# A change to a kernel

A Trainium2 kernel in raw Bass. Each change is traced through the code before it is run; then its result is given, and at the end why.

## The inputs

From the reference program:

~~~python
D_MODEL = 1024
BATCH = 1
SEQ = 256
DEPTH = 1
POOL_WINDOWS = (2, 4, 8, 16)
POOL_GROUPS = 4
POOL_GROUP_DIM = 128
POOL_WIDTH = POOL_GROUPS * POOL_GROUP_DIM
SB_HEADS = 8
SB_HEAD_DIM = 64
SB_WIDTH = SB_HEADS * SB_HEAD_DIM
Q_BLOCK = 128
IN_COLS = POOL_WIDTH + 3 * SB_WIDTH + 2 * D_MODEL
N_EXPERTS = 32
TOP_K = 4
D_EXPERT = D_MODEL
SWIGLU_LIMIT = 7.0
SWIGLU_ALPHA = 1.702
EXPERT_BLOCK = 256
EPS = 1e-6
kernel_name = "hybrid_pool_stickbreaking_moe_block"
_drawn_inputs = setup_inputs
def setup_inputs(seed: int = 0) -> dict:
    key = jax.random.key(seed)
    ks = jax.random.split(key, 20)
    f32 = jnp.float32
    nrm = lambda k, shape, fan_in: jax.random.normal(k, shape, f32) * (fan_in ** -0.5)
    L = DEPTH
    return {
        "x": jax.random.normal(ks[0], (BATCH, SEQ, D_MODEL), f32),
        "norm1_g": 1.0 + 0.05 * jax.random.normal(ks[1], (L, D_MODEL), f32),
        "w_in": nrm(ks[2], (L, D_MODEL, IN_COLS), D_MODEL),
        "q_norm_g": 1.0 + 0.05 * jax.random.normal(ks[3], (L, SB_HEAD_DIM), f32),
        "k_norm_g": 1.0 + 0.05 * jax.random.normal(ks[4], (L, SB_HEAD_DIM), f32),
        "w_pool_grp": nrm(ks[5], (L, POOL_GROUPS, POOL_GROUP_DIM, POOL_GROUP_DIM), POOL_GROUP_DIM),
        "pool_scale": 1.0 + 0.1 * jax.random.normal(ks[6], (L, POOL_WIDTH), f32),
        "w_pool_up": nrm(ks[7], (L, POOL_WIDTH, D_MODEL), POOL_WIDTH),
        "w_attn_up": nrm(ks[8], (L, SB_WIDTH, D_MODEL), SB_WIDTH),
        "w_out": nrm(ks[9], (L, D_MODEL, D_MODEL), D_MODEL),
        "norm2_g": 1.0 + 0.05 * jax.random.normal(ks[10], (L, D_MODEL), f32),
        "w_router": nrm(ks[11], (L, D_MODEL, N_EXPERTS), D_MODEL),
        "b_router": 0.01 * jax.random.normal(ks[12], (L, N_EXPERTS), f32),
        "w_gate_up": nrm(ks[13], (L, N_EXPERTS, D_MODEL, 2 * D_EXPERT), D_MODEL),
        "b_gate_up": 0.01 * jax.random.normal(ks[14], (L, N_EXPERTS, 2 * D_EXPERT), f32),
        "w_down": nrm(ks[15], (L, N_EXPERTS, D_EXPERT, D_MODEL), D_EXPERT),
        "b_down": 0.01 * jax.random.normal(ks[16], (L, N_EXPERTS, D_MODEL), f32),
    }
def setup_inputs(seed=0):
    import zlib
    import numpy as np
    out = dict(_drawn_inputs(seed))
    spreads = {}
    factors = {'b_router': 3.474, 'b_gate_up': 8.0, 'b_down': 8.0, 'q_norm_g': 3.04}
    for name, (base, spread) in spreads.items():
        noise = np.random.default_rng([zlib.crc32(name.encode()), seed]).standard_normal(out[name].shape)
        drawn = base * np.exp(spread * noise) if base else spread * noise
        out[name] = __import__('jax').numpy.asarray(drawn.astype(out[name].dtype))
    for name, factor in factors.items():
        out[name] = (out[name] * factor).astype(out[name].dtype)
    return out
~~~

## The kernel

This version passes the check below. Parts that the changes do not touch are left out, as marked.

~~~python
from contextlib import ExitStack
import concourse.bass as bass
from concourse import mybir
P = 128
ALU = mybir.AluOpType
ACT = mybir.ActivationFunctionType
F32 = mybir.dt.float32
F32R = mybir.dt.float32r
BF16 = mybir.dt.bfloat16
I32 = mybir.dt.int32
U32 = mybir.dt.uint32
AX_X = mybir.AxisListType.X
WINDOWS = (2, 4, 8, 16)
# ... lines 14 to 16 left out
EPS = 1e-6
FAR = 1000.0
MASKED = -1.0e30
def hybrid_block_kernel(nc, x, norm1_g, w_in, q_norm_g, k_norm_g, w_pool_grp, pool_scale, w_pool_up,
                        w_attn_up, w_out, norm2_g, w_router, b_router, w_gate_up, b_gate_up, w_down,
                        b_down, out):
    D = x.shape[2]
    S = x.shape[1]
    T = S // P
    KD = D // P
    E = w_router.shape[2]
    HD = q_norm_g.shape[1]
    HEADS = w_attn_up.shape[1] // HD
    PAIRS = HEADS // 2
    G = len(WINDOWS)
    BLK = 512
    FH = D // 2
    SLOTS = 64
    MAX_OVER = S * TOP_K // SLOTS
    ITEMS = E + MAX_OVER
    COLS = ITEMS + 2
# ... lines 38 to 40 left out
    PAD = max(WINDOWS)
# ... lines 42 to 45 left out
    w_in_b = w_in[0].rearrange("(k p) (b n) -> b p k n", p=P, n=BLK)
    with ExitStack() as ctx:
        def sb(name, shape, dt=F32):
            return ctx.enter_context(nc.sbuf_tensor(name, shape, dt))
        def sem(name):
            return ctx.enter_context(nc.semaphore(name))
# ... lines 52 to 60 left out
        ident = sb("ident", [P, P])
# ... lines 62 to 64 left out
        cols = sb("cols", [P, 24])
# ... lines 66 to 68 left out
        tiny = sb("tiny", [P, 48])
# ... lines 70 to 74 left out
        def carve(area, lo, *dims, dt=F32):
            n = 1
            for d in dims:
                n *= d
            words = n if dt in (F32, I32, U32) else n // 2
            v = area[:, lo:lo + words]
            if dt != F32:
                v = v.bitcast(dt)
            if len(dims) == 2:
                v = v.rearrange("p (a b) -> p a b", b=dims[1])
            if len(dims) == 3:
                v = v.rearrange("p (a b c) -> p a b c", b=dims[1], c=dims[2])
            return v
        NRAW, NHI, BW = 5, 2, KD * BLK
        HW = BW // 2
        HI_AT, PR_AT = 6, 5
        def buffer(name, at, dt):
            return nc.alloc_sbuf_tensor_at(name, [P, BW], dt, offset=ring_at + at * BW * 4)
        raw = [buffer(f"raw{j}", j, F32) for j in range(NRAW)]
        w_lo = [buffer(f"w_lo{j}", j, F32R) for j in range(NRAW)]
        w_hi = [buffer(f"w_hi{j}", HI_AT + j, F32R) for j in range(NHI)]
        mix_in = nc.alloc_sbuf_tensor_at("mix_in", [P, 2, 2, PAIRS, S], F32R, offset=ring_at + PR_AT * BW * 4)
        act_in = nc.alloc_sbuf_tensor_at("act_in", [P, 2, KD, S], F32R, offset=scratch_at)
        w_hi_f = [w[:].bitcast(F32) for w in w_hi]
        mix_f = mix_in[:].rearrange("p a b c n -> p (a b) (c n)").bitcast(F32)
        scratch = down_ring[:].rearrange("p a b c -> p (a b c)")
        x_sb = carve(area_x, 0, T, D)
        x_again = gate_ring[:, 4:8, 0:FH]
        out_sb = gate_ring[:, 4:8, FH:2 * FH]
# ... lines 104 to 114 stand in the diff
        uT = carve(area_m, 0, G, UW)
        rows = carve(area_m, 0, P)
        mid_part = carve(area_m, 0, 2 * D, dt=BF16)[0:E]
        qn = carve(area_m, 1088, T, BLK)
        kn = carve(area_m, 2176, T, BLK)
        sumA = carve(area_m, 1088, G, UW)
        sumB = carve(area_m, 2176, G, UW)
        gate_p = carve(area_m, 1088, KD, S)
        vn = carve(area_m, 3264, T, BLK)
        qT = carve(area_m, 4288, PAIRS, S)
        stage_up = carve(area_m, 3264, 2 * D)[0:E]
        attn_prob = carve(area_m, 5312, 2, 384)
        gate_a = carve(area_m, 5312, KD, S)
        grp_w = carve(area_m, 6336, G, P)
        from_key = carve(area_m, 6848, P)
        minus = carve(area_m, 6976, P)
        ident_bf = carve(area_m, 7104, P, dt=BF16)
        mask_bf = carve(area_m, 7168, P, dt=BF16)
        inv_count = carve(area_m, 7232, G, PAD)
        parts = carve(area_m, 0, T, 3 * D, dt=BF16)
# ... lines 135 to 170 left out
        bank = [ctx.enter_context(nc.psum_tensor(f"bank{i}", [P, 512], F32)) for i in range(8)]
        acc, (glu_b, lin_b, y_b, t_b) = bank[0:4], bank[4:8]
        s_x = [sem(f"x_loaded{t}") for t in range(T)]
        s_small, s_rw = sem("small_loaded"), sem("gains_loaded")
        s_bias = sem("biases_loaded")
        BLOCKS = ["q", "k", "v", "u", "gp0", "gp1", "pool_up", "ga0", "ga1", "attn_up", "out0", "out1"]
        s_load = [[sem(f"raw{j}_half{h}_loaded") for h in range(2)] for j in range(NRAW)]
        s_hi, s_lo = sem("first_parts_done"), sem("rests_done")
        s_unit, s_ev, s_ga = sem("unit_done"), sem("unit_evacuated"), sem("attn_gate_ready")
        s_sigp, s_half, s_mf, s_mhi = sem("pool_gate_ready"), sem("mix_hi"), sem("merged_sum"), sem("merged_hi")
        s_const = sem("constants_done")
        s_pool = sem("pool_order")
# ... lines 183 to 189 stand in the diff
        s_kz0 = sem("kz_zeroed")
        s_dT = sem("pool_diff_ready")
        s_z, s_ln, s_sp = sem("scores_done"), sem("ln_done"), sem("softplus_done")
        s_acc, s_prob, s_o = sem("logprob_done"), sem("prob_done"), sem("attn_done")
        s_oh, s_oT, s_mrg = sem("attnT_hi"), sem("attnT_ready"), sem("merged_ready")
        s_wo, s_x1 = sem("out_proj_done"), sem("x1_ready")
# ... lines 196 to 221 left out
        block = ctx.enter_context(nc.Block())
        col_of = {"u": 0, "q": 1, "k": 2, "v": 3, "gp0": 4, "gp1": 5, "ga0": 6, "ga1": 7}
        ROW_G1, ROW_G2, ROW_PS, ROW_Q, ROW_K = 0, KD, 2 * KD, 2 * KD + G, 2 * KD + G + 1
        NROWS = ROW_K + 1
        UNITS = [("u", 0), ("u", 1), ("gp0", 0), ("gp0", 1), ("mix", 0), ("mix", 1), ("gp1", 0), ("gp1", 1)] \
            + [("pool_up", j) for j in range(4)] + [("ga0", 0), ("ga0", 1), ("ga1", 0), ("ga1", 1)] \
# ... lines 228 to 233 stand in the diff
                return (s_first, b - 6) if h == 0 else (s_wo, 2 * b - 18)
            unit = UNITS.index((BLOCKS[b], 0))
            if BLOCKS[b] in ("pool_up", "attn_up"):
                return s_unit, unit + 2 * h + 2
            return s_unit, unit + h + 1
        BOTH, ONE, TWO = slice(0, 2), slice(0, 1), slice(1, 2)
        HI_OF = {0: (4, BOTH), 3: (5, ONE), 5: (5, TWO), 6: (6, BOTH), 8: (7, BOTH), 12: (8, BOTH), 14: (9, BOTH),
                 15: (10, ONE), 16: (10, TWO)}
# ... lines 242 to 255 stand in the diff
            return 2 * (h // 2 % 3) + h % 2
        SLOT = ((4, 5, 6, 7, 8, 9, 10, 11), (0, 1, 12, 13, 2, 3, 14, 15))
        @block.sync
        def _(sp):
            for t in range(T):
                sp.dma_start(x_sb[:, t], x_t[:, t]).then_inc(s_x[t], 16)
            def load_block(b):
                n = BLOCKS[b]
                if n in col_of:
                    src = w_in_b[col_of[n]]
                elif n.startswith("out"):
                    src = w_out[0].rearrange("(k p) (b n) -> b p k n", p=P, n=BLK)[int(n[3])]
                else:
                    src = {"pool_up": w_pool_up, "attn_up": w_attn_up}[n][0].rearrange("(k p) n -> p k n", p=P)
                cn = src.shape[2] // 2
                for h in range(2):
                    if b >= NRAW:
# ... lines 273 to 282 stand in the diff
            sp.dma_start(router_w[:], w_router[0].rearrange("(k p) e -> p k e", p=P)).then_inc(s_small, 16)
            sp.dma_start(router_b[:], b_router[0:1, :].to_broadcast([P, E])).then_inc(s_small, 16)
            with nc.allow_non_contiguous_dma(reason="one gain per partition and chunk, 4 KB in all"):
                sp.dma_start(pair_gain[:].rearrange("p (c j) -> p c j", j=2),
                             norm2_g[0].rearrange("(c p j) -> p c j", p=P, j=2)).then_inc(s_g2, 16)
            for b in range(NRAW, len(BLOCKS)):
                if b == 10:
                    sp.wait_ge(s_o, HEADS)
                    sp.dma_start(stage_up, b_gate_up[0]).then_inc(s_bias, 16)
                    sp.dma_start(stage_down, b_down[0]).then_inc(s_bias, 16)
                load_block(b)
# ... lines 294 to 353 left out
            before = sp.value_load(item_table[0:1, COLS + 1:COLS + 2], min_val=E // 2 - 2, max_val=ITEMS // 2 - 2)
# ... lines 355 to 383 left out
        def _(pool):
            order = [0]
            def link(ins):
                order[0] += 1
                ins.then_inc(s_pool, 1)
                pool.wait_ge(s_pool, order[0])
            consts = [0]
            def const(ins):
                consts[0] += 1
                ins.then_inc(s_const, 1)
                pool.wait_ge(s_const, consts[0])
# ... lines 395 to 402 left out
            pool.wait_ge(s_mean, 1)
            power(tiny[:, 4:6], tiny[:, 2:4], T).then_inc(s_rstd, 1)
            pool.wait_ge(s_rstd, 1)
# ... lines 406 to 422 left out
            pool.wait_ge(s_xT, 1)
            nc.gpsimd.memset(kz, 0.0).then_inc(s_kz0, 1)
            pool.wait_ge(s_kz0, 1)
            for n in range(2):
                pool.wait_ge(s_mean, 2 + n)
                power(tiny[:, 16 + 16 * n:32 + 16 * n], tiny[:, 16 + 16 * n:32 + 16 * n], 2 * HEADS) \
                    .then_inc(s_rstd, 1)
                pool.wait_ge(s_rstd, 2 + n)
            pool.wait_ge(s_mean, 4)
            power(tiny[:, 4:5], tiny[:, 2:3], 1).then_inc(s_rstd, 1)
            pool.wait_ge(s_rstd, 4)
# ... lines 434 to 442 left out
            pool.wait_ge(s_mean, 5)
            power(tiny[:, 5:6], tiny[:, 3:4], 1).then_inc(s_rstd, 1)
            pool.wait_ge(s_rstd, 5)
            pool.wait_ge(s_p1, T + 1)
            QW = D // 4
            for q in range(4):
                nc.gpsimd.tensor_tensor(parts[:, 0, 2 * D + q * QW:2 * D + (q + 1) * QW],
                                        rest[:, 0, q * QW:(q + 1) * QW],
                                        parts[:, 0, D + q * QW:D + (q + 1) * QW], ALU.subtract).then_inc(s_parts, 1)
            pool.wait_ge(s_parts, 4)
# ... lines 453 to 458 stand in the diff
            for t in range(T):
                act.wait_ge(s_x[t], 16)
                last = nc.scalar.activation(hT.rearrange("p a b -> p (a b)")[:, t * D:(t + 1) * D], x_sb[:, t],
                                            ACT.Square, accum_out=tiny[:, t:t + 1])
            last.then_inc(s_sumsq, 1)
            def split(b, which=slice(0, None)):
                for lo, n, _ in pieces(b)[which]:
# ... lines 466 to 484 stand in the diff
                    act.wait_ge(s_proj, 1 + 2 * n + t)
                    if n:
# ... lines 487 to 495 stand in the diff
                    for h in (2 * (t - 1), 2 * (t - 1) + 1):
                        act.wait_ge(s_acc, h + 1)
                        if h >= 2:
                            act.wait_ge(s_o, h - 1)
                        nc.scalar.activation(attn_prob[:, h % 2], bank[head_bank(h)][:, 0:384], ACT.Exp) \
                            .then_inc(s_prob, 1)
                if 0 <= t < PAIRS:
                    for h in (2 * t, 2 * t + 1):
# ... lines 504 to 506 left out
                        nc.scalar.activation(soft[:, h % 2], bank[head_bank(h)][:, 0:384], ACT.Abs).then_inc(s_act, 1)
                        act.wait_ge(s_act, 2 * h + 1)
                        nc.scalar.activation(soft[:, h % 2], soft[:, h % 2], ACT.Exp, scale=-1.0).then_inc(s_act, 1)
# ... lines 510 to 512 left out
                if 0 <= t - 2 < PAIRS:
                    for h in (2 * (t - 2), 2 * (t - 2) + 1):
                        act.wait_ge(s_o, h + 1)
                        r = slice(h % 2 * HD, (h % 2 + 1) * HD)
                        nc.scalar.activation(mix_in[r, 1, 0, h // 2, :], bank[head_bank(h)][r, 0:S], ACT.Copy) \
                            .then_inc(s_oh, 1)
                if n == 8:
                    act.wait_ge(s_ev, 8)
                    nc.scalar.activation(gate_p.rearrange("p a b -> p (a b)"), gate_p.rearrange("p a b -> p (a b)"),
                                         ACT.Sigmoid).then_inc(s_sigp, 1)
                if n in HI_OF:
                    split(*HI_OF[n])
                if name == "mix":
                    act.wait_ge(s_unit, n + 1)
                    for g in (2 * j, 2 * j + 1):
# ... lines 528 to 537 stand in the diff
                        .then_inc(s_mhi, 1)
            split(11)
            for t in range(T):
                act.wait_ge(s_x1, t + 1)
                nc.scalar.activation(gate_p.rearrange("p a b -> p (a b)")[:, t * D:(t + 1) * D], x1[:, t], ACT.Square,
                                     accum_out=tiny[:, t:t + 1]) \
                    .then_inc(s_sumsq, 1)
                act.wait_ge(s_hnT, t + 1)
                for k in range(KD // 2, KD):
                    nc.scalar.activation(hT[:, k, t * P:(t + 1) * P], bank[5 + 2 * t][:, (k % 4) * P:(k % 4 + 1) * P],
                                         ACT.Copy, scale=cols[:, ROW_G2 + k:ROW_G2 + k + 1]).then_inc(s_hT3, 1)
                act.wait_ge(s_rstd, 4 + t)
                nc.scalar.activation(parts[:, t, 0:D], x1[:, t], ACT.Copy, scale=tiny[:, 4 + t:5 + t]) \
                    .then_inc(s_p1, 1)
            for t in range(T):
                act.wait_ge(s_rest, t + 1)
                nc.scalar.activation(parts[:, t, D:2 * D], rest[:, t], ACT.Copy).then_inc(s_p1, 1)
            act.wait_ge(s_soft, 1)
            nc.scalar.activation(r_p, r_p, ACT.Exp).then_inc(s_softe, 1)
            def pair(i, first=False):
                for half in range(2):
                    act.wait_ge(s_glu, 2 * i + (half + 1))
                    nc.scalar.activation(sig, glu, ACT.Sigmoid, scale=ALPHA).then_inc(s_sig, 1)
# ... lines 561 to 572 left out
            nc.scalar.activation(o_T, t_b[0:E, :].rearrange("p (a n) -> p a n", n=P), ACT.Copy).then_inc(s_oTT, 1)
# ... lines 574 to 580 left out
            nc.scalar.activation(sig, glu, ACT.Sigmoid, scale=ALPHA).then_inc(s_sig, 1)
# ... lines 582 to 587 left out
            nc.scalar.activation(sig, glu, ACT.Sigmoid, scale=ALPHA).then_inc(s_sig, 1)
            act.wait_ge(s_du, n1 * NDOWN)
            nc.scalar.activation(y_even, y_b[:], ACT.Copy).then_inc(s_yeven, 1)
            act.wait_ge(s_du, (2 * final + 2) * NDOWN)
            nc.scalar.activation(y_odd, lin_b[:], ACT.Copy).then_inc(s_yodd, 1)
        @block.vector
        def _(dve):
            order = [0]
            def link(ins):
                order[0] += 1
                ins.then_inc(s_dve, 1)
                dve.wait_ge(s_dve, order[0])
            def tt(o, a, b, op):
                return nc.vector.tensor_tensor(o, a, b, op)
            def mean(n, view, width):
                nc.vector.tensor_scalar(view[0], view[1], 1.0 / width, EPS, ALU.mult, ALU.add).then_inc(s_mean, 1)
            for g, w in enumerate(WINDOWS):
                for t in range(PAD):
                    if t < w:
                        nc.vector.memset(inv_count[:, g, t:t + 1], 1.0 / (t + 1))
# ... lines 608 to 619 stand in the diff
            def split(b, which=slice(0, None)):
                for lo, n, number in pieces(b)[which]:
# ... lines 622 to 645 stand in the diff
                       bank[PROJ[n] + t][:].rearrange("p (h d) -> p h d", d=HD),
                       v[:, t * HEADS:(t + 1) * HEADS].unsqueeze(2).to_broadcast([P, HEADS, HD]), ALU.mult) \
                        .then_inc(s_qkn, 1)
                if n == 0:
                    split(2)
            for b in range(2):
                dve.wait_ge(s_tr, 1)
                nc.vector.tensor_scalar(qT[:, 2 * b:2 * b + 2, :], bank[TR[0] + b][:].rearrange("p (a n) -> p a n", n=S),
                                        cols[:, ROW_Q:ROW_Q + 1], float(HD) ** -0.5, ALU.mult, ALU.mult) \
                    .then_inc(s_qk, 1)
            split(3, ONE)
            dve.wait_ge(s_tr, 2)
            dve.wait_ge(s_kz0, 1)
            kz_v = kz.rearrange("p (a h) n -> p a h n", h=2)
            for b in range(2):
                for half in range(2):
                    r = slice(half * HD, (half + 1) * HD)
                    nc.vector.tensor_scalar(kz_v[r, 2 * b:2 * b + 2, half, :],
                                            bank[TR[1] + b][r, :].rearrange("p (a n) -> p a n", n=S),
                                            cols[r, ROW_K:ROW_K + 1], None, ALU.mult).then_inc(s_qk, 1)
# ... lines 666 to 671 left out
            def second_half(stage, dst):
                mid = mid_part[:, 0:stage.shape[1]]
                link(nc.vector.tensor_copy(mid, stage))
                link(tt(stage, stage, mid, ALU.subtract))
                link(nc.vector.tensor_copy(dst[E:2 * E, :], mid))
                link(nc.vector.tensor_copy(dst[2 * E:3 * E, :], stage))
            for n, (name, j) in enumerate(UNITS):
                t = STEP.get(n, -1)
                if 0 <= t < PAIRS:
                    for h in (2 * t, 2 * t + 1):
# ... lines 682 to 684 left out
                        nc.vector.scalar_tensor_tensor(out=spos[:, h % 2], in0=bank[head_bank(h)][:, 0:384],
                                                       scalar=0.0, in1=soft[:, h % 2], op0=ALU.max,
                                                       op1=ALU.add).then_inc(s_sp, 1)
                if 0 <= t - 2 < PAIRS:
                    for h in (2 * (t - 2), 2 * (t - 2) + 1):
                        dve.wait_ge(s_oh, h + 1)
                        r = slice(h % 2 * HD, (h % 2 + 1) * HD)
# ... lines 692 to 700 stand in the diff
                        for level in range(G):
                            dst = (sumA, sumB)[level % 2]
                            step = 1 << level
                            link(tt(dst[:, level:, PAD:], src[:, level:, PAD:], src[:, level:, PAD - step:UW - step],
                                    ALU.add))
                            src = dst
                        for g, w in enumerate(WINDOWS):
                            s = (sumA, sumB)[g % 2][:, g]
                            link(tt(s[:, 0:PAD], s[:, PAD:2 * PAD], inv_count[:, g, :], ALU.mult))
                            nc.vector.scalar_tensor_tensor(out=uT[:, g, 2 * PAD:], in0=s[:, 2 * PAD:], scalar=1.0 / w,
                                                           in1=uT[:, g, 2 * PAD:], op0=ALU.mult, op1=ALU.subtract)
                            link(tt(uT[:, g, PAD:2 * PAD], s[:, 0:PAD], uT[:, g, PAD:2 * PAD], ALU.subtract))
                        nc.vector.memset(tiny[:, 7:8], 0.0).then_inc(s_dT, 1)
# ... lines 714 to 720 stand in the diff
                        last = nc.vector.scalar_tensor_tensor(
                            out=mix_in[:, 0, 1, g, :], in0=both[:, g % 2], scalar=cols[:, ROW_PS + g:ROW_PS + g + 1],
                            in1=mix_f[:, 0, g * S:(g + 1) * S], op0=ALU.mult, op1=ALU.subtract)
                    last.then_inc(s_ev, 1)
                elif name == "pool_up":
                    dve.wait_ge(s_sigp, 1)
# ... lines 727 to 744 stand in the diff
                    tt(act_in[:, 1, 2 * j:2 * j + 2, :], m, carve(act_f[:, 0, :], 2 * j * S, 2, S), ALU.subtract) \
                        .then_inc(s_mrg, 1)
                if n in LO_OF:
                    split(*LO_OF[n])
            split(10, TWO)
            split(11)
            second_half(stage_up, bias_up)
            nc.vector.memset(tiny[:, 7:8], 0.0).then_inc(s_bready, 1)
            def add_x(n, t):
                dve.wait_ge(s_wo, 2 * n + t + 1)
                return tt(x1[:, t, n * FH:(n + 1) * FH], acc[2 * t + n][:], x_sb[:, t, n * FH:(n + 1) * FH], ALU.add)
            def mean_square(t):
                dve.wait_ge(s_sumsq, 6 + t)
                mean(3 + t, (tiny[:, 2 + t:3 + t], tiny[:, t:t + 1]), D)
            def router_in(t):
                dve.wait_ge(s_hnT, t + 1)
                tt(hT[:, 0:KD // 2, t * P:(t + 1) * P], bank[4 + 2 * t][:].rearrange("p (a n) -> p a n", n=P),
                   cols[:, ROW_G2:ROW_G2 + KD // 2].unsqueeze(2).to_broadcast([P, KD // 2, P]), ALU.mult) \
# ... lines 763 to 768 left out
            def top(t):
                dve.wait_ge(s_lg, t + 1)
                dve.wait_ge(s_rstd, 4 + t)
# ... lines 772 to 788 left out
            dve.wait_ge(s_const, N_CONST)
# ... lines 790 to 793 left out
            with nc.allow_low_precision(reason="sums of four zeros and ones, at most one of them a one"):
                nc.vector.tensor_reduce(r_sel, eq4.rearrange("p t r e -> p t e r"), AX_X, ALU.add).then_inc(s_sel, 1)
            tt(r_p, r_top, r_top[:, :, 0:1].to_broadcast([P, T, 8]), ALU.subtract).then_inc(s_soft, 1)
# ... lines 797 to 803 left out
            def places(at):
                tt(place_bf.rearrange("p t (j s) -> p t j s", s=SLOTS),
                   iota64[:].unsqueeze(1).unsqueeze(1).to_broadcast([P, T, 2, SLOTS]),
                   pos_item[:, :, at].unsqueeze(3).to_broadcast([P, T, 2, SLOTS]), ALU.is_equal).then_inc(s_onehot, 1)
            def gated(at):
                tt(place_g.rearrange("p t (j s) -> p t j s", s=SLOTS),
                   place_bf.rearrange("p t (j s) -> p t j s", s=SLOTS),
                   gate_item[:, :, at].unsqueeze(3).to_broadcast([P, T, 2, SLOTS]), ALU.mult).then_inc(s_place, 1)
# ... lines 812 to 814 left out
            def evacuate_gather(r):
                src = (t_b, y_b)[r][:].rearrange("p (a n) -> p a n", n=P)
                g = pair_gain[:, 4 * r:4 * r + 4].unsqueeze(2).to_broadcast([P, 4, P])
                tt(hT_items[:, 4 * r:4 * r + 4, :], src, g, ALU.mult).then_inc(s_gev, 1)
            places(slice(0, 2))
            nc.vector.memset(tiny[:, 7:8], 0.0).then_inc(s_sr, 1)
            dve.wait_ge(s_p1, 2 * T)
            tt(parts[:, 1, 2 * D:3 * D], rest[:, 1], parts[:, 1, D:2 * D], ALU.subtract).then_inc(s_parts_b, 1)
# ... lines 823 to 871 left out
            nc.vector.tensor_scalar(item_table[0:1, E:ITEMS], row, -1.0 / SLOTS, None, ALU.mult).then_inc(s_ids, 1)
            def pair(i, span):
                for half in range(2):
# ... lines 875 to 880 left out
                    nc.vector.scalar_tensor_tensor(out=lin, in0=lin, scalar=1.0, in1=glu, op0=ALU.add,
                                                   op1=ALU.mult).then_inc(s_dve2, 1)
# ... lines 883 to 887 left out
                    tt(lin, lin, sig, ALU.mult).then_inc(s_actr, 1)
# ... lines 889 to 912 left out
            for half in range(2):
# ... lines 914 to 921 left out
                nc.vector.scalar_tensor_tensor(out=lin, in0=lin, scalar=1.0, in1=glu, op0=ALU.add,
                                               op1=ALU.mult).then_inc(s_dve2, 1)
                dve.wait_ge(s_dve2, n1)
                dve.wait_ge(s_sig, n1)
                tt(lin, lin, sig, ALU.mult).then_inc(s_actr, 1)
# ... lines 927 to 929 left out
            for t in range(T):
                dve.wait_ge(s_again, 16 * T)
                for n in range(2):
                    dve.wait_ge(s_sum, t + 1)
                    tt(out_sb[:, 2 * t + n], acc[2 * t + n][:], x_again[:, 2 * t + n], ALU.add).then_inc(s_outv, 1)
        @block.tensor
        def _(pe):
# ... lines 937 to 969 stand in the diff
                if between:
# ... lines 971 to 986 stand in the diff
            def transposed(src, b, count):
                pe.wait_ge(s_qkn, count)
                for a in range(PAIRS):
                    for t in range(T):
                        last = nc.tensor.transpose(
# ... lines 992 to 999 stand in the diff
            pe.wait_ge(s_qk, 6)
            pe.wait_ge(s_vn, T)
            for n, (name, j) in enumerate(UNITS):
                t = STEP.get(n, -1)
                if 0 <= t - 2 < PAIRS:
                    pe.wait_ge(s_prob, 2 * (t - 2) + 2)
                    for key in range(T):
                        for half in range(2):
                            h = 2 * (t - 2) + half
                            o = bank[head_bank(h)][half * HD:(half + 1) * HD, :]
                            last = mm(o[:, key * P:S], vn[:, key, h * HD:(h + 1) * HD],
                                      attn_prob[:, half, key * S:(key + 1) * S - key * P], key == 0)
                            if key == T - 1:
                                last.then_inc(s_o, 1)
                if 0 <= t - 1 < PAIRS:
                    for h in (2 * (t - 1), 2 * (t - 1) + 1):
                        pe.wait_ge(s_sp, h + 1)
                        o, s = bank[head_bank(h)], spos[:, h % 2]
                        mm(o[:, 0:S + P], from_key, s, False)
                        mm(o[:, P:S], minus, s[:, S:S + P], False).then_inc(s_acc, 1)
                if 0 <= t < PAIRS:
                    if t >= 3:
                        pe.wait_ge(s_oT, 2 * (t - 3) + 2)
                    for h in (2 * t, 2 * t + 1):
# ... lines 1024 to 1027 left out
                        mm(o[:, S:S + P], ident_bf, mask_bf, False).then_inc(s_z, 1)
# ... lines 1029 to 1031 left out
                for half in range(2):
# ... lines 1033 to 1040 left out
                    if name in ("pool_up", "attn_up"):
                        which = name == "attn_up"
                        if j == 0 and half == 0:
                            pe.wait_ge(s_oT, HEADS) if which else unit_wait(pe, 5)
# ... lines 1045 to 1055 left out
                last.then_inc(s_unit, 1)
# ... lines 1057 to 1073 left out
            for t in range(T):
                for h in range(2):
# ... lines 1076 to 1080 left out
                    if t == 1 and h == 0:
                        last.then_inc(s_first, 1)
# ... lines 1083 to 1089 left out
            pe.wait_ge(s_const, N_CONST)
            mm(lin_b[:, 0:E], below_bf[:], r_sel[:, 0], True)
            mm(lin_b[:, E:2 * E], ones_bf[:], r_sel[:, 0], False)
            mm(lin_b[:, E:2 * E], below_bf[:], r_sel[:, 1], False).then_inc(s_cnt, 1)
            def gather(r, third=None):
                o = (t_b, y_b)[r]
                first = True
                for t in range(T):
                    for part in range(3):
                        if third and part == 2:
                            third(t)
                        for k in range(4 * r, 4 * r + 4):
                            lo = part * D + k // 2 * 2 * P
# ... lines 1103 to 1127 left out
            def blocks_before():
                pe.wait_ge(s_tabv, 1)
                mm(y_b[0:1, 128:129], o_neg[:, 0:1], o_cnt[:, 0:1], False)
                mm(y_b[0:E, 64:64 + MAX_OVER], below_bf[0:E, 0:E], o_cbf, False).then_inc(s_tab, 1)
            def over_items():
# ... lines 1133 to 1140 left out
                mm(y_b[0:1, 192:192 + MAX_OVER], o_neg[:, 0:1], o_sel[:, 1], False).then_inc(s_tab, 1)
# ... lines 1142 to 1145 left out
            def pair(i, after):
                for half in range(2):
# ... lines 1148 to 1154 left out
                    for c in range(2):
                        for b, m in ((glu_b, 0), (lin_b, 1)):
                            lo = m * D + c * FH
                            mm(b[c * SLOTS:(c + 1) * SLOTS, :], sel_item[:, half, :], bias_up[:, lo:lo + FH], True)
                    for k in range(KD):
# ... lines 1160 to 1164 left out
                        for b, m in ((glu_b, 0), (lin_b, 1)):
                            for c in range(2):
                                lo = m * D + c * FH
# ... lines 1168 to 1191 left out
                    for c in range(FH // P):
                        lo = c // 2 * 2 * P
# ... lines 1194 to 1221 left out
            def gate_up(half, n0, ks):
                for k in ks:
# ... lines 1224 to 1228 left out
                    for b, m in ((glu_b, 0), (lin_b, 1)):
                        for c in range(2):
                            lo = m * D + c * FH
# ... lines 1232 to 1238 left out
            def act_transposed(n1):
                pe.wait_ge(s_actr, n1)
                for c in range(FH // P):
                    lo = c // 2 * 2 * P
# ... lines 1243 to 1319 left out
~~~

## The check

Each version is built for the chip and then run in the instruction-level simulator with its race detector on. The run must end, and the outputs must be finite and agree with the reference within bounds. A version can fail by a data race, a semaphore race, a deadlock, NaN or inf, wrong values, a read of memory that it has not written, or a refusal by the build. The simulator fills memory that was never written with NaN and refuses most reads of bytes that still belong to an earlier tile.

## Change 1, to the kernel above

~~~diff
--- before.py
+++ after.py
@@ -104,11 +104,12 @@
         act_f = act_in[:].rearrange("p a k n -> p a (k n)").bitcast(F32)
         hT = carve(scratch, 0, KD, S)
         kz = carve(scratch, 4096, HEADS, S)
-        xn = carve(scratch, 4096, T, D)
         x1 = carve(scratch, 4096, T, D)
         squares = carve(scratch, 6144, 2, BLK)
         soft = carve(scratch, 6144, 2, 384)
         spos = carve(scratch, 6912, 2, 384)
+        rstd_rows = carve(scratch, 7680, S)
+        rstd_diag = carve(scratch, 7936, S)
         stage_down = carve(scratch, 6144, D)[0:E]
         rest = carve(scratch, 2048, T, D)
         UW = PAD + S
@@ -183,7 +184,9 @@
         s_dve, s_dve2 = sem("dve_order"), sem("dve_loop_order")
         s_act = sem("act_order")
         s_sumsq, s_mean, s_rstd = sem("sumsq_done"), sem("mean_done"), sem("rstd_done")
-        s_xn, s_xT, s_hTh, s_hT = sem("xn_ready"), sem("x_transposed"), sem("hT_hi"), sem("hT_ready")
+        s_xT, s_hTh, s_hT = sem("x_transposed"), sem("xT_hi"), sem("xT_ready")
+        s_block0, s_diag, s_spread, s_spreadv = (sem("first_block_loaded"), sem("rstd_on_diagonal"), sem("rstd_spread"),
+                                                 sem("rstd_rows_ready"))
         s_rows, s_cols = sem("rows_transposed"), sem("cols_ready")
         s_proj, s_first = sem("projected"), sem("first_half_projected")
         s_qkn, s_vn, s_tr, s_qk = sem("qk_normed"), sem("v_ready"), sem("qk_transposed"), sem("qk_ready")
@@ -228,6 +231,8 @@
             + [("attn_up", j) for j in range(4)]
         STEP = {0: 0, 1: 1, 2: 2, 3: 3, 6: 4, 7: 5}
         def used(b, h):
+            if b == 0:
+                return s_proj, 2
             if BLOCKS[b] in ("q", "k", "v"):
                 return (s_first, b + 1) if h == 0 else (s_proj, 2 * b + 2)
             if BLOCKS[b] in ("out0", "out1"):
@@ -242,14 +247,12 @@
         LO_OF = {0: (4, BOTH), 3: (5, ONE), 5: (5, TWO), 6: (6, BOTH), 9: (7, ONE), 10: (7, TWO), 12: (8, BOTH),
                  14: (9, BOTH), 15: (10, ONE)}
         def pieces(b):
-            n = 4 if b == 0 else 2
-            before = 0 if b == 0 else 4 + 2 * (b - 1)
-            return [(i * BW // n, BW // n, before + i + 1) for i in range(n)]
+            if b == 0:
+                return [(0, BLK, 1), (BLK, BLK, 2)] + [(2 * i * BLK, 2 * BLK, 2 + i) for i in range(1, KD // 2)]
+            before = 1 + KD // 2 + 2 * (b - 1)
+            return [(i * HW, HW, before + i + 1) for i in range(2)]
         def unit_wait(eng, n):
-            if UNITS[n][0].startswith("ga"):
-                eng.wait_ge(s_ga, n - 11)
-            else:
-                eng.wait_ge(s_ev, n + 1 if n < 12 else n - 3)
+            eng.wait_ge(s_ev, n + 1)
         PROJ = (6, 2, 4)
         TR = (0, 6)
         def head_bank(h):
@@ -273,10 +276,9 @@
                         sp.wait_ge(*used(b - NRAW, h))
                     sp.dma_start(raw[b % NRAW][:, h * HW:(h + 1) * HW].rearrange("p (k n) -> p k n", n=cn),
                                  src[:, :, h * cn:(h + 1) * cn]).then_inc(s_load[b % NRAW][h], 16)
-            for r, src in ((ROW_G1, norm1_g), (ROW_G2, norm2_g), (ROW_PS, pool_scale)):
-                n = src.shape[1] // P
-                sp.dma_start(rows[r:r + n, :], src[0].rearrange("(k p) -> k p", p=P)).then_inc(s_rw, 16)
-            load_block(0)
+            for c in range(KD // 2):
+                sp.dma_start(raw[0][:, 2 * c * BLK:2 * (c + 1) * BLK].rearrange("p (k n) -> p k n", n=BLK),
+                             w_in_b[col_of["q"]][:, 2 * c:2 * c + 2, :]).then_inc(s_block0, 16)
             sp.dma_start(grp_w, w_pool_grp[0].rearrange("g c d -> c g d")).then_inc(s_small, 16)
             for b in range(1, NRAW):
                 load_block(b)
@@ -453,6 +455,9 @@
         N_CONST = 16
         @block.scalar
         def _(act):
+            for r, src in ((ROW_G1, norm1_g), (ROW_G2, norm2_g), (ROW_PS, pool_scale)):
+                n = src.shape[1] // P
+                act.dma_start(rows[r:r + n, :], src[0].rearrange("(k p) -> k p", p=P)).then_inc(s_rw, 16)
             for r, src in ((ROW_Q, q_norm_g), (ROW_K, k_norm_g)):
                 for half in range(2):
                     act.dma_start(rows[r:r + 1, half * HD:(half + 1) * HD], src).then_inc(s_rw, 16)
@@ -466,19 +471,21 @@
                     h = lo // HW
                     if b >= NHI:
                         act.wait_ge(*used(b - NHI, h))
-                    act.wait_ge(s_load[b % NRAW][h], 16 * (b // NRAW) + 16)
+                    if b == 0:
+                        act.wait_ge(s_block0, 16 * (lo // (2 * BLK) + 1))
+                    else:
+                        act.wait_ge(s_load[b % NRAW][h], 16 * ((b if b % NRAW else b - NRAW) // NRAW) + 16)
                     nc.scalar.activation(w_hi[b % NHI][:, lo:lo + n], raw[b % NRAW][:, lo:lo + n], ACT.Copy) \
                         .then_inc(s_hi, 1)
-            split(0, slice(0, 2))
-            act.wait_ge(s_cols, 1)
-            act.wait_ge(s_xT, 1)
-            act.wait_ge(s_mean, 1)
-            for k in range(KD):
-                if k == KD // 2:
-                    split(0, slice(2, 3))
-                nc.scalar.activation(act_in[:, 0, k, :], bank[k // 2][:, (k % 2) * S:(k % 2 + 1) * S], ACT.Copy,
-                                     scale=cols[:, ROW_G1 + k:ROW_G1 + k + 1]).then_inc(s_hTh, 1)
-            split(0, slice(3, 4))
+            for n in range(1 + KD // 2):
+                split(0, slice(n, n + 1))
+                for k in ((0,), (1,), (2, 3), (4, 5), (6, 7))[n]:
+                    if k == 0:
+                        act.wait_ge(s_cols, 1)
+                    if k % 2 == 0:
+                        act.wait_ge(s_xT, k // 2 + 1)
+                    nc.scalar.activation(act_in[:, 0, k, :], bank[k // 2][:, (k % 2) * S:(k % 2 + 1) * S], ACT.Copy,
+                                         scale=cols[:, ROW_G1 + k:ROW_G1 + k + 1]).then_inc(s_hTh, 1)
             split(1)
             for n in range(2):
                 for t in range(T):
@@ -487,9 +494,11 @@
                         act.wait_ge(s_mean, 2)
                     nc.scalar.activation(squares[:, t], bank[PROJ[n] + t][:], ACT.Square).then_inc(s_sumsq, 1)
                 split(2 + n)
+            act.wait_ge(s_rstd, 1)
             for t in range(T):
                 act.wait_ge(s_proj, 5 + t)
-                nc.scalar.activation(vn[:, t], bank[PROJ[2] + t][:], ACT.Copy).then_inc(s_vn, 1)
+                nc.scalar.activation(vn[:, t], bank[PROJ[2] + t][:], ACT.Copy, scale=tiny[:, 4 + t:5 + t]) \
+                    .then_inc(s_vn, 1)
             for n, (name, j) in enumerate(UNITS):
                 t = STEP.get(n, -1)
                 if 0 <= t - 1 < PAIRS:
@@ -528,10 +537,9 @@
                         nc.scalar.activation(mix_in[:, 0, 0, g, :], bank[6 + n % 2][:, (g % 2) * S:(g % 2 + 1) * S],
                                              ACT.Copy, scale=cols[:, ROW_PS + g:ROW_PS + g + 1]).then_inc(s_half, 1)
                 if name.startswith("ga"):
-                    act.wait_ge(s_unit, n + 1)
+                    act.wait_ge(s_ev, n + 1)
                     k = 4 * int(name[2]) + 2 * j
-                    nc.scalar.activation(gate_a[:, k:k + 2, :], bank[6 + n % 2][:].rearrange("p (a n) -> p a n", n=S),
-                                         ACT.Sigmoid).then_inc(s_ga, 1)
+                    nc.scalar.activation(gate_a[:, k:k + 2, :], gate_a[:, k:k + 2, :], ACT.Sigmoid).then_inc(s_ga, 1)
                 if name == "attn_up":
                     act.wait_ge(s_mf, j + 1)
                     nc.scalar.activation(act_in[:, 0, 2 * j:2 * j + 2, :], gate_p[:, 2 * j:2 * j + 2, :], ACT.Copy) \
@@ -608,12 +616,6 @@
                 if w < PAD:
                     nc.vector.memset(inv_count[:, g, w:PAD], 1.0 / w)
             link(nc.vector.memset(tiny[:, 7:8], 0.0))
-            dve.wait_ge(s_sumsq, 1)
-            mean(0, (tiny[:, 2:4], tiny[:, 0:2]), D)
-            dve.wait_ge(s_rstd, 1)
-            for t in range(T):
-                nc.vector.tensor_scalar(xn[:, t], x_sb[:, t], tiny[:, 4 + t:5 + t], None, ALU.mult) \
-                    .then_inc(s_xn, 1)
             dve.wait_ge(s_rows, 1)
             nc.vector.tensor_copy(cols[:, 0:NROWS], bank[4][:, 0:NROWS]).then_inc(s_cols, 1)
             dve.wait_ge(s_cols, 1)
@@ -622,24 +624,39 @@
                     dve.wait_ge(s_hi, number)
                     tt(w_lo[b % NRAW][:, lo:lo + n], raw[b % NRAW][:, lo:lo + n], w_hi_f[b % NHI][:, lo:lo + n],
                        ALU.subtract).then_inc(s_lo, 1)
-            split(0, slice(0, 2))
-            for k in range(KD):
-                if k == KD // 2:
-                    split(0, slice(2, 3))
-                dve.wait_ge(s_hTh, k // 2 * 2 + 2)
-                nc.vector.scalar_tensor_tensor(out=act_in[:, 1, k, :], in0=bank[k // 2][:, (k % 2) * S:(k % 2 + 1) * S],
-                                               scalar=cols[:, ROW_G1 + k:ROW_G1 + k + 1],
-                                               in1=act_f[:, 0, k * S:(k + 1) * S], op0=ALU.mult,
-                                               op1=ALU.subtract).then_inc(s_hT, 1)
-            split(0, slice(3, 4))
+            for n in range(1 + KD // 2):
+                split(0, slice(n, n + 1))
+                for k in ((0,), (1,), (2, 3), (4, 5), (6, 7))[n]:
+                    dve.wait_ge(s_hTh, k // 2 * 2 + 2)
+                    nc.vector.scalar_tensor_tensor(out=act_in[:, 1, k, :],
+                                                   in0=bank[k // 2][:, (k % 2) * S:(k % 2 + 1) * S],
+                                                   scalar=cols[:, ROW_G1 + k:ROW_G1 + k + 1],
+                                                   in1=act_f[:, 0, k * S:(k + 1) * S], op0=ALU.mult,
+                                                   op1=ALU.subtract).then_inc(s_hT, 1)
+                if n == 0:
+                    dve.wait_ge(s_sumsq, 1)
+                    mean(0, (tiny[:, 2:4], tiny[:, 0:2]), D)
             split(1)
+            dve.wait_ge(s_mean, 1)
+            link(nc.vector.tensor_scalar(tiny[:, 8:10], tiny[:, 2:4], EPS, None, ALU.mult))
+            dve.wait_ge(s_rstd, 1)
+            for t in range(T):
+                last = nc.vector.tensor_scalar(rstd_diag[:, t * P:(t + 1) * P], ident[:], tiny[:, 4 + t:5 + t], None,
+                                               ALU.mult)
+            last.then_inc(s_diag, 1)
             for n, dst in enumerate((qn, kn)):
                 v = tiny[:, 16 + 16 * n:32 + 16 * n]
                 for t in range(T):
                     dve.wait_ge(s_sumsq, 2 + 2 * n + t)
                     link(nc.vector.tensor_reduce(v[:, t * HEADS:(t + 1) * HEADS],
                                                  squares[:, t].rearrange("p (h d) -> p h d", d=HD), AX_X, ALU.add))
-                mean(1 + n, (v, v), HD)
+                for t in range(T):
+                    u = v[:, t * HEADS:(t + 1) * HEADS]
+                    last = nc.vector.tensor_scalar(u, u, 1.0 / HD, tiny[:, 8 + t:9 + t], ALU.mult, ALU.add)
+                last.then_inc(s_mean, 1)
+                if n == 0:
+                    dve.wait_ge(s_spread, 1)
+                    nc.vector.tensor_scalar(rstd_rows, bank[1][:, 0:S], -1.0, None, ALU.mult).then_inc(s_spreadv, 1)
                 dve.wait_ge(s_rstd, 2 + n)
                 for t in range(T):
                     tt(dst[:, t].rearrange("p (h d) -> p h d", d=HD),
@@ -692,9 +709,12 @@
                         tt(mix_in[r, 1, 1, h // 2, :], bank[head_bank(h)][r, 0:S],
                            mix_f[r, 2, h // 2 * S:(h // 2 + 1) * S], ALU.subtract).then_inc(s_oT, 1)
                 both = bank[6 + n % 2][:].rearrange("p (a n) -> p a n", n=S)
+                scale = rstd_rows.unsqueeze(1).to_broadcast([P, 2, S])
                 if name == "u":
                     dve.wait_ge(s_unit, n + 1)
-                    nc.vector.tensor_copy(uT[:, 2 * j:2 * j + 2, PAD:], both).then_inc(s_ev, 1)
+                    if j == 0:
+                        dve.wait_ge(s_spreadv, 1)
+                    tt(uT[:, 2 * j:2 * j + 2, PAD:], both, scale, ALU.mult).then_inc(s_ev, 1)
                     if j == 1:
                         dve.wait_ge(s_ev, n + 1)
                         src = uT
@@ -714,7 +734,7 @@
                 elif name.startswith("gp"):
                     dve.wait_ge(s_unit, n + 1)
                     k = 4 * int(name[2]) + 2 * j
-                    nc.vector.tensor_copy(gate_p[:, k:k + 2, :], both).then_inc(s_ev, 1)
+                    tt(gate_p[:, k:k + 2, :], both, scale, ALU.mult).then_inc(s_ev, 1)
                 elif name == "mix":
                     for g in (2 * j, 2 * j + 1):
                         dve.wait_ge(s_half, 2 * j + 2)
@@ -727,18 +747,22 @@
                     dve.wait_ge(s_unit, n + 1)
                     v = gate_p[:, 2 * j:2 * j + 2, :]
                     tt(v, both, v, ALU.mult).then_inc(s_ev, 1)
-                elif n == 13:
+                elif name.startswith("ga"):
+                    dve.wait_ge(s_unit, n + 1)
+                    k = 4 * int(name[2]) + 2 * j
+                    tt(gate_a[:, k:k + 2, :], both, scale, ALU.mult).then_inc(s_ev, 1)
+                if n == 13:
                     dve.wait_ge(s_bias, 32)
                     first_half(stage_down, bias_down)
                     second_half(stage_down, bias_down)
-                elif n == 15:
+                if n == 15:
                     first_half(stage_up, bias_up)
-                elif name == "attn_up":
+                if name == "attn_up":
                     dve.wait_ge(s_unit, n + 1)
                     dve.wait_ge(s_ga, 4)
                     v, m = gate_a[:, 2 * j:2 * j + 2, :], gate_p[:, 2 * j:2 * j + 2, :]
                     tt(v, both, v, ALU.mult).then_inc(s_ev, 1)
-                    dve.wait_ge(s_ev, n - 3)
+                    dve.wait_ge(s_ev, n + 1)
                     tt(m, m, v, ALU.add).then_inc(s_mf, 1)
                     dve.wait_ge(s_mhi, j + 1)
                     dve.wait_ge(s_mf, j + 1)
@@ -937,33 +961,47 @@
             def mm(o, lhsT, rhs, start):
                 return nc.tensor.matmul(o, lhsT, rhs, start=start, stop=True, skip_group_check=True)
             pe.wait_ge(s_const, 1)
-            pe.wait_ge(s_rw, 16 * 7)
-            nc.tensor.transpose(bank[4][:, 0:NROWS], rows[0:NROWS], ident[0:NROWS, 0:NROWS]).then_inc(s_rows, 1)
-            pe.wait_ge(s_xn, T)
-            for k in range(KD):
-                for t in range(T):
+            for t in range(T):
+                pe.wait_ge(s_x[t], 16)
+                for k in range(KD):
                     last = nc.tensor.transpose(bank[k // 2][:, (k % 2) * S + t * P:(k % 2) * S + (t + 1) * P],
-                                               xn[:, t, k * P:(k + 1) * P], ident[:])
-            last.then_inc(s_xT, 1)
+                                               x_sb[:, t, k * P:(k + 1) * P], ident[:])
+                    if t == T - 1 and k % 2:
+                        last.then_inc(s_xT, 1)
+                if t == 0:
+                    pe.wait_ge(s_rw, 16 * 7)
+                    nc.tensor.transpose(bank[4][:, 0:NROWS], rows[0:NROWS], ident[0:NROWS, 0:NROWS]) \
+                        .then_inc(s_rows, 1)
             def mm3(o, stat, mov, start):
                 mm(o, stat[0], mov[0], start)
                 mm(o, stat[0], mov[1], False)
                 return mm(o, stat[1], mov[0], False)
             def weights(b, h, at, n):
-                at += h * HW
+                at = 2 * at + h * n if b == 0 else at + h * HW
                 return w_hi[b % NHI][:, at:at + n], w_lo[b % NRAW][:, at:at + n]
             def acts(k, cols_at=0, n=S):
                 return act_in[:, 0, k, cols_at:cols_at + n], act_in[:, 1, k, cols_at:cols_at + n]
             def wait_split(b, h):
                 pe.wait_ge(s_lo, pieces(b)[h][2])
             HB = BLK // 2
+            def project_first(banks):
+                for k in range(KD):
+                    pe.wait_ge(s_hT, k + 1)
+                    if k < 2 or k % 2 == 0:
+                        pe.wait_ge(s_lo, k + 1 if k < 2 else k // 2 + 2)
+                    for t in range(T):
+                        for h in range(2):
+                            last = mm3(banks[t][:, h * HB:(h + 1) * HB], acts(k, t * P, P), weights(0, h, k * HB, HB),
+                                       k == 0 and h == 0)
+                            if k == KD - 1 and h == 0 and t == 0:
+                                last.then_inc(s_first, 1)
+                        if k == KD - 1:
+                            last.then_inc(s_proj, 1)
             def project(b, banks, ready, done, between=None):
                 for t, k in [(t, k) for k in range(KD) for t in range(T)]:
                     if t == 0:
                         ready(k)
-                        if b == 0 and k % 4 == 0:
-                            pe.wait_ge(s_lo, k // 4 + 1)
-                        if b and k == 0:
+                        if k == 0:
                             wait_split(b, 0)
                     last = mm3(banks[t][:, 0:HB], acts(k, t * P, P), weights(b, 0, k * HB, HB), k == 0)
                 last.then_inc(s_first, 1)
@@ -971,16 +1009,12 @@
                     between()
                 for t in range(T):
                     for k in range(KD):
-                        if t == 0 and b == 0 and k % 4 == 0:
-                            pe.wait_ge(s_lo, k // 4 + 3)
-                        if t == 0 and b and k == 0:
+                        if t == 0 and k == 0:
                             wait_split(b, 1)
                         last = mm3(banks[t][:, HB:BLK], acts(k, t * P, P), weights(b, 1, k * HB, HB), False)
                     last.then_inc(done, 1)
             def no_wait(k):
                 pass
-            def hT_there(k):
-                pe.wait_ge(s_hT, k + 1)
             def merged_there(k):
                 if k % 2 == 0:
                     pe.wait_ge(s_mrg, k // 2 + 1)
@@ -992,8 +1026,12 @@
                             bank[b + a // 2][:, (a % 2) * S + t * P:(a % 2) * S + (t + 1) * P],
                             src[:, t, a * P:(a + 1) * P], ident[:])
                 last.then_inc(s_tr, 1)
-            project(0, bank[PROJ[0]:PROJ[0] + T], hT_there, s_proj)
+            project_first(bank[PROJ[0]:PROJ[0] + T])
+            pe.wait_ge(s_diag, 1)
+            pe.wait_ge(s_const, 5)
+            mm(bank[1][:, 0:S], minus, rstd_diag, True).then_inc(s_spread, 1)
             project(1, bank[PROJ[1]:PROJ[1] + T], no_wait, s_proj)
+            pe.wait_ge(s_spreadv, 1)
             transposed(qn, TR[0], T)
             project(2, bank[PROJ[2]:PROJ[2] + T], no_wait, s_proj, lambda: transposed(kn, TR[1], 2 * T))
             pe.wait_ge(s_const, 7)
~~~

### Trace

1. The hunks, in order.
- Views: `xn` goes; `rstd_rows` (scratch 7680..7935) and `rstd_diag` (7936..8191) arrive.
- Semaphores: `s_xn` goes; `s_block0`, `s_diag`, `s_spread`, `s_spreadv` arrive.
- `used(0, h)` becomes `(s_proj, 2)`.
- `pieces(0)` becomes five pieces; `unit_wait` always uses `s_ev`.
- SP: the three row loads leave for ACT; block 0 becomes four DMAs on `s_block0`, in k-major layout.
- ACT: new waits in `split`; copies of `act_in` interleaved with pieces; `vn` scaled by rstd; sigmoid of `gate_a` in place.
- DVE: `xn` goes; diagonal, EPS term, `rstd_rows`, and scaling of u, gp and ga arrive.
- PE: x is transposed directly, `s_xT` reaches 4, `project_first` and the spread matmul into bank 1 arrive, and `weights` gets a block 0 branch.

2. Arithmetic of the deferred norm. `tiny[:, 2:4]` holds mean(x²)+EPS, which is 1/rstd². With raw q = q/rstd, the normed q equals raw q times (mean(raw q²) + EPS/rstd²)^-1/2. `tiny[:, 8:10]` is EPS times `tiny[:, 2:4]`, added by `tensor_scalar(u, u, 1.0 / HD, tiny[:, 8 + t:9 + t], ALU.mult, ALU.add)`. That agrees. v is scaled per token in partitions; u, gp and ga are scaled along the free dimension by `rstd_rows`. The pool-up and attn-up units do not take x directly and are not scaled.

3. Block 0 layout. Piece list with BLK=512: (0,512,1), (512,512,2), (1024,1024,3), (2048,1024,4), (3072,1024,5). It covers 4096 words. For b=1 `before` is 5, so numbers are 6 and 7. `weights(0,h,k*HB,HB)` starts at 512k + 256h, as loaded. `project_first` waits `s_lo` for 1, 2, 3, 4, 5 at k=0,1,2,4,6: each matches the piece with that k. These counts close.

4. Loads of block 0. SP issues, for c=0..3 and with no wait between them:
`sp.dma_start(raw[0][:, 2 * c * BLK:2 * (c + 1) * BLK]..., ...).then_inc(s_block0, 16)`.
All four may be in flight and share one semaphore, total 64. ACT waits `act.wait_ge(s_block0, 16 * (lo // (2 * BLK) + 1))`:
 - lo=0: 16; lo=512: 16; lo=1024: 32; lo=2048: 48; lo=3072: 64.
Does 16 mean that DMA c=0 has landed? Each of up to 16 engines adds 1 when its own share lands. One engine may finish its share of c=0 and c=1 while another has not finished c=0; two increments from the first replace the missing one. The Trainium skill's DMA page says exactly this: with two DMAs in flight on one semaphore, the earlier wait can pass before that DMA has fully landed, and it asks for one semaphore per in-flight slot. It also says completion is not FIFO per issuing engine.

5. Does something else order ACT's read of `raw[0][:, 0:512]` after DMA c=0? Before the first `nc.scalar.activation(w_hi[0][:, lo:lo + n], raw[0][:, lo:lo + n], ACT.Copy)` ACT waits only `s_x[t]` and `s_block0`. `s_x` belongs to the x loads. No other semaphore is given by the block 0 DMAs. SP does not wait between issues. So the waits for 16, 32 and 48 can be met by increments of different DMAs; only the 64 is sound.

6. Compare the other DMA counts. `s_x[t]` is one per tile. `s_load[j][h]` is one per buffer half, reissued only after `used`. `s_rw` is awaited at `16 * 7`, its whole total, and `s_bias` at 32, its whole total. Moving three of the `s_rw` loads to ACT keeps the sum at 7. The partial thresholds on `s_block0` therefore have no counterpart in these.

7. Wait for later blocks in raw slot 0. Block 0 no longer adds to `s_load[0]`. b=5: `(b - NRAW) // NRAW` = 0, so 16; b=10: 1, so 32. Correct. Reload of raw[0] for b=5 waits `s_proj` 2, after all PE reads; PE reads follow `s_lo` 5, so DVE's and ACT's reads are done too.

8. `s_first` and `s_proj`. `project_first` gives `s_first` once (k=7, t=0, h=0) and `s_proj` twice. Project 1 brings them to 2 and 4. Start flag: only k=0, h=0 sets it, once per bank; h=1 finds cleared bits and overwrites, then adds. Sound.

9. Banks. Transposes fill banks 0..3, rows bank 4. ACT reads k even and odd of a bank, DVE waits `s_hTh` for `k // 2 * 2 + 2`, so no two readers meet in a bank. The spread matmul writes bank 1 after `s_hT` 8. DVE reads it after `s_spread`; PE waits `s_spreadv` before `transposed(qn, TR[0], T)` writes bank 1. Closed.

10. Deadlock? ACT's interleaved loop depends on `s_cols` and `s_xT`; DVE gives `s_cols` before any wait on ACT. DVE's k=0 needs `s_hTh` 2, which ACT gives at n=1 without needing DVE's pieces. `s_diag` needs `s_rstd` 1, from Pool after `s_mean` 1. PE's wait for `s_const` 5 depends on constants in lines left out; likewise whether `minus` is among the first five.

11. ACT's dropped `s_mean` wait: squares of x write hT and ACT later writes `act_in[:, 0, k]`. If `scratch_at` is where the ring begins, these overlap, with both writers on ACT, a strict FIFO queue. The Trainium skill states a stale read on one engine only for read after write; write after write is not covered, so this stays a lesser doubt.

12. Gates. DVE writes `gate_a[:, k:k + 2, :]` after `s_unit`, ACT waits `s_ev` n+1, and DVE's attn_up waits `s_ga` 4. `s_ev` now gains one per unit, so `unit_wait` at n+1 and the `s_ev` wait at attn_up agree. Scratch up to word 8191 rests on the size of `down_ring`, which is left out.

13. Weighing. Arithmetic, layout, counts and banks hold. The one firm fault is the partial waits on `s_block0`: four unordered DMAs add to one semaphore and ACT's waits for 16, 32 and 48 can be met by any of their increments. It stands on the very first split, before other doubts, and the race detector looks for it directly. The same defect could be reported as a race on `raw[0]`, but its form is a wait met by different increments. The forecast is a semaphore race.

Verdict before the run: it fails with a semaphore race (chance of passing: 8 in 100).

### Result

The version failed with a semaphore race.

~~~text
SemaphoreRace: Activation (I-785) waits for semaphore $135 first_block_loaded >= 16, which can be met by SP (I-68) (incremented it to 16) and also by SP (I-71) (incremented it to 64): on hardware the wait may pass after either.
~~~

## Trying a fix

Steps 4 and 5 found this. Activation I-785 is the first split's wait for 16 on `s_block0` ($135, `first_block_loaded`); SP I-68 and I-71 are block 0's first and last DMAs, nominally reaching 16 and 64. Each DMA needs its own semaphore.

~~~diff
--- before.py
+++ after.py
@@ -186,6 +186,6 @@
         s_sumsq, s_mean, s_rstd = sem("sumsq_done"), sem("mean_done"), sem("rstd_done")
         s_xT, s_hTh, s_hT = sem("x_transposed"), sem("xT_hi"), sem("xT_ready")
-        s_block0, s_diag, s_spread, s_spreadv = (sem("first_block_loaded"), sem("rstd_on_diagonal"), sem("rstd_spread"),
-                                                 sem("rstd_rows_ready"))
+        s_block0 = [sem(f"first_block{c}_loaded") for c in range(KD // 2)]
+        s_diag, s_spread, s_spreadv = sem("rstd_on_diagonal"), sem("rstd_spread"), sem("rstd_rows_ready")
         s_rows, s_cols = sem("rows_transposed"), sem("cols_ready")
         s_proj, s_first = sem("projected"), sem("first_half_projected")
@@ -279,5 +279,5 @@
             for c in range(KD // 2):
                 sp.dma_start(raw[0][:, 2 * c * BLK:2 * (c + 1) * BLK].rearrange("p (k n) -> p k n", n=BLK),
-                             w_in_b[col_of["q"]][:, 2 * c:2 * c + 2, :]).then_inc(s_block0, 16)
+                             w_in_b[col_of["q"]][:, 2 * c:2 * c + 2, :]).then_inc(s_block0[c], 16)
             sp.dma_start(grp_w, w_pool_grp[0].rearrange("g c d -> c g d")).then_inc(s_small, 16)
             for b in range(1, NRAW):
@@ -473,5 +473,5 @@
                         act.wait_ge(*used(b - NHI, h))
                     if b == 0:
-                        act.wait_ge(s_block0, 16 * (lo // (2 * BLK) + 1))
+                        act.wait_ge(s_block0[lo // (2 * BLK)], 16)
                     else:
                         act.wait_ge(s_load[b % NRAW][h], 16 * ((b if b % NRAW else b - NRAW) // NRAW) + 16)
~~~

Piece starts 0 and 512 pick semaphore 0, and 1024, 2048 and 3072 pick 1, 2 and 3; each gets one DMA and the full count of 16, so no other load can satisfy a wait. Three more semaphores are used, likely within what is available; the count of those in use is not made here. The remaining risk is a fault hidden so far, such as step 11's dropped wait or the left-out constants behind `s_const` 5; neither looks likely enough to expect failure. Chance of passing: 83 in 100.

The patched version failed with a data race.

~~~text
RaceCondition: Single-core race (core 0)
WRITE(act_in_62) without proper synchronization with prior op WRITE(down_ring) which is Activation instruction #8, but this WRITE is only synchronized with Activation instructions through #0.
Prior Instruction I-781 : ACT Activation wait:S[x_loaded0]>=16 out=[dt.float32@down_ring_set:[[8192, 128], [1, 1024]], dt.float32@tiny_set:[[48, 128], [1, 1]]] in=[dt.float32@area_x_set:[[2048, 128], [1, 1024]], 0, 1, 0] func=ActivationFunctionType.Square 
Current Instruction I-788 : ACT Activation wait:S[x_transposed]>=1 out=[dt.float32r@act_in_62_set:[[4096, 128], [1, 256]]] in=[dt.float32@bank0_set:[[512, 128], [1, 256]], 0, dt.float32@cols_set:[[24, 128], [1, 1]], 0] func=ActivationFunctionType.Copy  update:S[xT_hi]++1
~~~

### A second try, on top of the first

The `s_block0` race is gone and a second fault shows, the one step 11 left as a lesser doubt. I-781 is ACT's `Square` for t=0, which waits for `x_loaded0` and writes 1024 words of `down_ring` through `hT`. I-788 is the `act_in` copy at k=0, which waits for `s_xT` 1 and writes 256 words at `scratch_at`, on those same bytes. Both are ACT writes, and the detector counts I-788 as synchronized only through ACT instruction #0, while I-781 is #8. Now `s_cols` and `s_xT` say nothing of it. ACT needs `s_sumsq` 1 before k=0; that also covers k=4..7, which overwrite t=1's words.

~~~diff
--- before.py
+++ after.py
@@ -482,4 +482,5 @@
                 for k in ((0,), (1,), (2, 3), (4, 5), (6, 7))[n]:
                     if k == 0:
+                        act.wait_ge(s_sumsq, 1)
                         act.wait_ge(s_cols, 1)
                     if k % 2 == 0:
~~~

The count of 1 comes only from the last `Square`, which follows t=0's on the same in-order engine, so both writes precede every `act_in` copy. The increment stands before the wait in ACT's own program, so no deadlock arises, and later increments follow the wait. DVE's half of `act_in` starts at word 2048, beyond the squares. A later fault, at the reused scratch or in left-out lines, is still possible. Chance of passing: 84 in 100.

The patched version passed the check.

The last run confirms both waits for the check; the patched version was not run on a chip. The patch cures both faults: the finished squares precede the `act_in` copies, while the four-part load and the interleaving stay. The first split still runs ahead of the new wait; placing that wait right behind `last.then_inc(s_sumsq, 1)` would also order the writes, but would hold that split back.

## Why change 1 failed

Where several DMAs in flight add to one semaphore, a wait for less than their total identifies no single DMA, because each of up to 16 engines posts its own increments; the rule is on the Trainium skill's DMA page. Before the change each half of block 0 had its own `s_load[0][h]`.

The second rule is that two ACT writes to the same bytes need an order that the detector can follow; program order on ACT did not satisfy it.

A chip could be harmed by the first fault (not run). By the same page, early engine completions of a later DMA can fill the count before the earlier one has landed, and it reports stale partitions on trn2. ACT could then copy stale words of `raw[0]` into `w_hi[0]`.

The trace in hindsight. The forecast of a semaphore race was right, and steps 4 and 5 decided it. Step 10 left `s_const` 5 and step 12 the size of `down_ring` to lines left out; the patched version keeps the code of both, so they close for the check. Step 11 found the overlap of the squares with `act_in` but ranked it a lesser doubt because ACT's queue is in order. The run of the first patch showed that the checker refuses it, so step 13's single firm fault was one too few. No run shows whether a chip would suffer from that second fault.

To carry over. When a load is cut into several DMAs so that a consumer can start early, check whether any wait is for less than the total of a semaphore that several DMAs in flight increment. DMAs that are in flight together and awaited separately need a semaphore each; one semaphore may serve several in turn, as `s_load[j][h]` does, where the later is issued only after the earlier is known to have landed. When a wait is deleted, list every order it carried, including that between two writes of one engine to reused bytes.
